# Hybrid transformer block: two attention kinds, gated projections, top-2 mixture of experts

A Trainium2 kernel in Tile, and a series of changes to it. Each change is traced through the code, then its result is given.

The kernel runs two kinds of attention, gated projections with a router, and a mixture of 32 experts on 1024 tokens. Apart from the router's, the products of `z2_chunk`, `branches`, `out_proj` and the experts run as three float32r matmuls on a high and a low part. `stage_moe` walks the experts: weight pieces arrive by DMA in `mraw` tiles, the Scalar engine writes `mhi`, the Vector or GpSimd engine writes `mlo`, and the Tensor engine multiplies them with the transposed token rows `XT` or, for `w2`, with the transposed gate products `GT`. Three `X` buffers receive gathered token rows in rotation, and results are scattered to `ys`; rows beyond the 96 slots of an expert are handled in `overflow`. Semaphores are derived from tracked tile accesses, and each tag of each pool has a fixed number of slots that tiles take at their first write and return after their last access.

## The inputs

The reference program's inputs, by name, type and shape:

~~~text
x: float32 [1, 1024, 1024]
g_mix: float32 [1, 1024]
w_in: float32 [1, 1024, 5128]
b_fgate: float32 [1, 8]
b_gate: float32 [1, 2048]
lam_q1: float32 [1, 64]
lam_k1: float32 [1, 64]
lam_q2: float32 [1, 64]
lam_k2: float32 [1, 64]
g_subln: float32 [1, 128]
w_pa: float32 [1, 512, 1024]
w_pb: float32 [1, 512, 1024]
w_o: float32 [1, 1024, 1024]
g_moe: float32 [1, 1024]
w_group: float32 [1, 1024, 4]
b_group: float32 [1, 4]
w_expert: float32 [1, 1024, 32]
b_expert: float32 [1, 4, 8]
w1: float32 [1, 32, 1024, 512]
w3: float32 [1, 32, 1024, 512]
w2: float32 [1, 32, 512, 1024]
g_final: float32 [1024]
~~~

## The kernel

This version passes the check below. Parts that the changes do not touch are left out, as marked.

~~~python
import math
from contextlib import ExitStack
import concourse.bass as bass
import concourse.tile as tile
from concourse import mybir
from concourse._compat import with_exitstack
F32 = mybir.dt.float32
F32R = mybir.dt.float32r
BF16 = mybir.dt.bfloat16
I32 = mybir.dt.int32
AF = mybir.ActivationFunctionType
OP = mybir.AluOpType
AX = mybir.AxisListType
PSUM = bass.MemoryType.PSUM
S = 1024
D = 1024
NT = S // 128
KC = D // 128
FOX_H = 8
DIFF_H = 4
N_EXP = 32
N_GRP = 4
PER_GRP = 8
D_EXP = 512
EPS = 1e-6
NEG = -1e30
LAM_INIT = 0.8 - 0.6 * math.exp(0.0)
C_FQ, C_FK, C_FV, C_FF = 0, 512, 1024, 1536
C_DQ, C_DK, C_DV, C_G = 1544, 2056, 2568, 3080
CAP = 96
N_OVF = 21
PAD_ID = 4096.0
def f32(ap):
    return ap.bitcast(F32)
def split(nc, hi, lo, src, scale=None):
    if scale is None:
        nc.scalar.activation(hi, src, AF.Copy)
        nc.vector.tensor_tensor(lo, src, f32(hi), op=OP.subtract)
    else:
        nc.scalar.activation(hi, src, AF.Copy, scale=scale)
        nc.vector.scalar_tensor_tensor(lo, src, scale, f32(hi), op0=OP.mult, op1=OP.subtract)
class Block:
    def __init__(self, ctx, tc, a):
        self.ctx, self.tc, self.nc, self.a = ctx, tc, tc.nc, a
        self.dbg = {}
    def pool(self, st, name, bufs=1, **kw):
        return st.enter_context(self.tc.tile_pool(name=name, bufs=bufs, reuse_waits="tile", **kw))
    def dram(self, name, shape, dt):
        return self.tc.dram_tile(shape, dt, name=name)
    def constants(self):
        nc, a = self.nc, self.a
        c = self.cst = self.pool(self.ctx, "cst")
        jp = c.tile([128, 128], I32, name="jp")
        nc.gpsimd.iota(jp, pattern=[[1, 128]], base=0, channel_multiplier=-1)
        self.ident = c.tile([128, 128], F32, name="ident")
        nc.vector.tensor_scalar(self.ident, jp, 0.0, None, op0=OP.is_equal)
        self.identb = c.tile([128, 128], BF16, name="identb")
        nc.vector.tensor_scalar(self.identb, jp, 0.0, None, op0=OP.is_equal)
        self.cmask = c.tile([128, 128], BF16, name="cmask")
        nc.vector.tensor_scalar(self.cmask, jp, 0.0, NEG, op0=OP.is_gt, op1=OP.mult)
        self.before = c.tile([128, 128], BF16, name="before")
        nc.vector.tensor_scalar(self.before, jp, 0.0, None, op0=OP.is_gt)
        self.onesb = c.tile([128, 128], BF16, name="onesb")
        nc.vector.memset(self.onesb, 1.0)
        self.ones1 = c.tile([128, 1], F32, name="ones1")
        nc.vector.memset(self.ones1, 1.0)
        self.mhalf = c.tile([128, 8], F32, name="mhalf")
        nc.vector.memset(self.mhalf, -0.5)
        self.bgate = c.tile([128, 16], F32, name="bgate")
        with nc.allow_non_contiguous_dma(reason="bias column"):
            nc.sync.dma_start(self.bgate, a["b_gate"][0].rearrange("(c p) -> p c", p=128))
            self.gsub = c.tile([128, 1], F32, name="gsub")
            nc.sync.dma_start(self.gsub, a["g_subln"][0].rearrange("(p o) -> p o", o=1))
        nc.vector.tensor_scalar(self.gsub, self.gsub, 1.0 - LAM_INIT, None, op0=OP.mult)
        self.bff = c.tile([128, FOX_H], F32, name="bff")
        nc.sync.dma_start(self.bff, self.bcast(a["b_fgate"]))
        lt = c.tile([128, 4, 64], F32, name="lt")
        for i, n in enumerate(("lam_q1", "lam_k1", "lam_q2", "lam_k2")):
            nc.sync.dma_start(lt[:, i], self.bcast(a[n]))
        ls = c.tile([128, 4], F32, name="ls")
# ... lines 81 to 84 left out
        self.nlam = c.tile([128, 1], F32, name="nlam")
        nc.vector.tensor_sub(self.nlam, ls[:, 3:4], ls[:, 2:3])
        nc.vector.tensor_scalar(self.nlam, self.nlam, LAM_INIT, None, op0=OP.subtract)
    def bcast(self, ap, n=128):
        ap = ap if len(ap.shape) == 1 else ap.rearrange(
            " ".join("abcd"[:len(ap.shape)]) + " -> (" + " ".join("abcd"[:len(ap.shape)]) + ")")
        return bass.AP(tensor=ap.tensor, offset=ap.offset, ap=[[0, n], [1, ap.shape[0]]])
    def rstd(self, pool, ss, n, tag):
        nc = self.nc
        m = pool.tile([128, 1], F32, name=tag + "m")
        nc.vector.tensor_scalar(m, ss, 1.0 / n, EPS, op0=OP.mult, op1=OP.add)
        r = pool.tile([128, 1], F32, name=tag + "r")
        nc.gpsimd.tensor_tensor(r, m, self.mhalf[:, 0:1], op=OP.pow)
        return r
    def stage_z1(self):
# ... lines 100 to 102 left out
        self.ffall = self.cst.tile([128, NT, FOX_H], F32, name="ffall")
        with ExitStack() as st:
# ... lines 105 to 108 left out
            gm = gp.tile([128, D], F32, name="gm")
            W = {}
            def load_w(c):
                c0, w = ((C_FV, 256), (C_FV + 256, 264), (C_DV, 256), (C_DV + 256, 256))[c]
                raw = wp.tile([128, KC, 264], F32, name="wraw")
                hi = wp.tile([128, KC, 264], F32R, name="whi")
                lo = wp.tile([128, KC, 264], F32R, name="wlo")
                src = a["w_in"][0].rearrange("(c p) n -> p c n", p=128)
                for k in range(0, KC, 4):
                    nc.sync.dma_start(raw[:, k:k + 4, :w], src[:, k:k + 4, c0:c0 + w])
                    split(nc, hi[:, k:k + 4, :w], lo[:, k:k + 4, :w], raw[:, k:k + 4, :w])
                W[c] = hi, lo, w
            def norm(t):
                xt = xp.tile([128, D], F32, name="xt")
# ... lines 123 to 125 left out
                h = xp.tile([128, D], F32, name="h")
                ss = xp.tile([128, 1], F32, name="ss")
# ... lines 128 to 130 left out
                for k in range(0, KC, 4):
                    ps = pp.tile([128, 4, 128], F32, name="pt")
# ... lines 133 to 136 left out
            def values(c, t):
                hi, lo, w = W[c]
                ps = pp.tile([128, 264], F32, name="pv")
# ... lines 140 to 145 left out
                vs = xp.tile([128, 512], F32R, name="vs", bufs=3)
# ... lines 147 to 165 left out
    def stage_forget(self):
        nc = self.nc
        self.fscr = self.dram("fscr", [FOX_H, S], F32)
        with ExitStack() as st:
# ... lines 170 to 173 left out
            ab = p.tile([128, n], F32, name="ab")
# ... lines 175 to 177 left out
            lf = p.tile([128, n], F32, name="lf")
            nc.vector.scalar_tensor_tensor(lf, x, 0.0, ab, op0=OP.min, op1=OP.subtract)
            st_ = p.tile([128, NT, 64], F32R, name="lfs")
# ... lines 181 to 184 left out
            ji = p.tile([128, S], I32, name="ji")
            nc.gpsimd.iota(ji, pattern=[[1, S]], base=0, channel_multiplier=-1)
            tri = p.tile([128, S], F32R, name="tri")
            nc.vector.tensor_scalar(tri, ji, 0.0, None, op0=OP.is_ge)
            ps = pp.tile([64, S], F32, name="pf")
# ... lines 190 to 195 left out
            t1 = p.tile([8, S], F32, name="t1")
# ... lines 197 to 199 left out
    def z2_setup(self, st):
        self.qscr_f = self.dram("qscr_f", [FOX_H, 128, S], F32)
        self.kscr_f = self.dram("kscr_f", [FOX_H, 128, S], F32)
        self.qscr_d = self.dram("qscr_d", [2 * DIFF_H, 128, S], F32)
        self.kscr_d = self.dram("kscr_d", [2 * DIFF_H, 128, S], F32)
        self.gscr = self.dram("gscr", [2 * D, S], F32)
        p = self.pool(st, "ht", side="right")
        self.hT = [p.tile([128, KC, S], F32R, name=f"ht{i}") for i in range(2)]
        self.wzp = self.pool(st, "wz", 2, side="right")
        self.szp = self.pool(st, "sz", 2, side="right")
        self.ppz = self.pool(st, "pz2", 2, space=PSUM)
    def z2_chunk(self, c0, kind, scr, j):
        nc = self.nc
        src = self.a["w_in"][0].rearrange("(c p) n -> p c n", p=128)
        raw = self.wzp.tile([128, KC, 128], F32, name="zraw")
        hi = self.wzp.tile([128, KC, 128], F32R, name="zhi")
        lo = self.wzp.tile([128, KC, 128], F32R, name="zlo")
# ... lines 217 to 219 left out
        for hb in range(2):
            tk = slice(hb * 512, (hb + 1) * 512)
            ps = self.ppz.tile([128, 512], F32, name="pz")
            for k in range(KC):
                nc.tensor.matmul(ps, hi[:, k], self.hT[0][:, k, tk], start=(k == 0), stop=False)
                nc.tensor.matmul(ps, hi[:, k], self.hT[1][:, k, tk], start=False, stop=False)
                nc.tensor.matmul(ps, lo[:, k], self.hT[0][:, k, tk], start=False, stop=(k == KC - 1))
            sh = self.szp.tile([128, 512], F32, name="sh")
            if kind == "g":
                nc.scalar.activation(sh, ps, AF.Sigmoid, bias=self.bgate[:, j:j + 1])
                nc.sync.dma_start(scr[j * 128:(j + 1) * 128, tk], sh)
            else:
                sl = self.szp.tile([128, 512], F32, name="sl")
                split(nc, sh.bitcast(F32R), sl.bitcast(F32R), ps, 0.125 if kind == "q" else None)
                for i in range(2):
                    nc.sync.dma_start(scr[j + i, 0:64, tk], sh[64 * i:64 * i + 64])
                    nc.sync.dma_start(scr[j + i, 64:128, tk], sl[64 * i:64 * i + 64])
    def z2_qk(self, cq, ck, qs, ks):
        for j in range(4):
            self.z2_chunk(cq + 128 * j, "q", qs, 2 * j)
            self.z2_chunk(ck + 128 * j, "k", ks, 2 * j)
    def z2_gates(self):
        for j in range(16):
            self.z2_chunk(C_G + 128 * j, "g", self.gscr, j)
    def att_setup(self, st):
# ... lines 245 to 253 left out
        self.op = self.pool(st, "oo", 2)
        self.pps = self.pool(st, "ps", 3, space=PSUM)
        self.ppt = self.pool(st, "pt", 2, space=PSUM)
        self.ppo = self.pool(st, "po", 1, space=PSUM)
    def scores(self, Q, Qx, K, i, bias, mask):
        nc = self.nc
        qs = slice(i % 4 * 128, (i % 4 + 1) * 128)
        n = (i + 1) * 128
        t = self.tp.tile([128, S], F32, name="te")
        nm = None
        for c0 in range(0, n, 512):
            w = min(512, max(256, n - c0))
            v = min(512, n - c0)
            ps = self.pps.tile([128, 512], F32, name="ps")
            diag = mask and c0 <= i * 128 < c0 + 512
            nc.tensor.matmul(ps[:, :w], Q[:, qs], K[:, c0:c0 + w], start=True, stop=False)
            nc.tensor.matmul(ps[:, :w], Qx[:, qs], K[:, c0:c0 + w], start=False, stop=not diag)
            if diag:
                nc.tensor.matmul(ps[:, i * 128 - c0:n - c0], self.identb, self.cmask, start=False, stop=True)
            m = self.sp.tile([128, 1], F32, name="nm")
            nc.vector.tensor_tensor_reduce(out=t[:, c0:c0 + v], in0=ps[:, :v], in1=bias[:, c0:c0 + v], scale=-1.0,
                                           scalar=3.0e38 if nm is None else nm, op0=OP.add, op1=OP.min, accum_out=m)
            nm = m
        rs = self.sp.tile([128, 1], F32, name="rs")
        nc.scalar.activation(t[:, :n], t[:, :n], AF.Exp, scale=-1.0, bias=nm, accum_out=rs)
        return t, rs
    def pt_tiles(self, i):
        PT = [[self.ptp.tile([128, 4, 256], F32R, name=f"PT{s}") for _ in range(0, i + 2, 4)] for s in range(2)]
        for s in range(2):
            self.nc.gpsimd.memset(f32(PT[s][(i + 1) // 4][:, (i + 1) % 4, 0:128]), 0.0)
        return PT
    def probs_T(self, e, i, PT):
        nc = self.nc
        q0 = (i % 2) * 128
        for b in range(0, i + 1, 4):
            m = min(4, i + 1 - b)
            ps = self.ppt.tile([128, 4, 128], F32, name="pt")
            for j in range(m):
                nc.tensor.transpose(ps[:, j], e[:, (b + j) * 128:(b + j + 1) * 128], self.ident)
            split(nc, PT[0][b // 4][:, :m, q0:q0 + 128], PT[1][b // 4][:, :m, q0:q0 + 128], ps[:, :m])
    def row_bcast(self, ps, col, m):
        for b in range(4):
            self.nc.tensor.transpose(ps[:m, b * 128:(b + 1) * 128], col[:, b:b + 1].to_broadcast([128, m]), self.ident)
    def load_k(self, ks, h, hb):
        n = (hb + 1) * 512
        k = self.kp.tile([128, S], F32R, name="kk")
        self.nc.sync.dma_start(f32(k[:, :n]), ks[h, :, :n])
        return k
    def load_q(self, qs, h, hb):
        nc = self.nc
        c = slice(hb * 512, (hb + 1) * 512)
        q = self.qp.tile([128, 512], F32R, name="qq")
        nc.sync.dma_start(f32(q), qs[h, :, c])
        x = self.qp.tile([128, 512], F32R, name="qq")
        nc.sync.dma_start(f32(x[0:64]), qs[h, 64:128, c])
        nc.sync.dma_start(f32(x[64:128]), qs[h, 0:64, c])
        return q, x
    def store_o(self, row, m, hb, o32):
        nc = self.nc
        hi = self.op.tile([128, 512], F32R, name="ohi")
        lo = self.op.tile([128, 512], F32R, name="olo")
        split(nc, hi[:m], lo[:m], o32)
        for s, x in ((0, hi), (1, lo)):
            nc.sync.dma_start(self.oscr[s][row:row + m, hb * 512:(hb + 1) * 512], f32(x[:m]))
    def fox_head(self, h):
        nc = self.nc
        K = self.load_k(self.kscr_f, h, 1)
        nF = self.bp.tile([128, S], F32, name="nF")
        nc.sync.dma_start(nF, self.bcast(self.fscr[h]))
        V = None
        for hb in range(2):
            Q, Qx = self.load_q(self.qscr_f, h, hb)
            if V is None:
                V = self.vp.tile([128, NT, 128], F32R, name="v")
                nc.sync.dma_start(f32(V), self.vscr_f.rearrange("(b p) h d -> p b h d", p=128)[:, :, h])
            po = self.ppo.tile([128, 512], F32, name="po")
            rsum = self.sp.tile([128, 4], F32, name="rsum")
            for g in range(2):
                i0 = 4 * hb + 2 * g
                PT = self.pt_tiles(i0)
# ... lines 334 to 341 left out
            pr = self.ppt.tile([128, 512], F32, name="pt")
            self.row_bcast(pr, rsum, 64)
            t = self.op.tile([128, 512], F32, name="ot", bufs=1)
            nc.scalar.activation(t[0:64], po[64:128], AF.Copy)
            nc.vector.tensor_add(t[0:64], po[0:64], t[0:64])
            nc.vector.tensor_mul(t[0:64], pr[0:64], t[0:64])
            self.store_o(h * 64, 64, hb, t[0:64])
    def diff_bias(self):
        nc = self.nc
        self.bscr = self.dram("bscr", [DIFF_H, 128, S], F32)
        with ExitStack() as st:
            p = self.pool(st, "db")
            di = p.tile([128, S], I32, name="di")
            nc.gpsimd.iota(di, pattern=[[1, S]], base=-(S - 128), channel_multiplier=-1)
            dist = p.tile([128, S], F32, name="dist")
            nc.vector.tensor_copy(dist, di)
            nc.scalar.activation(dist, dist, AF.Abs)
            nc.vector.memset(dist[0:64, S - 64:], -NEG)
            b = p.tile([128, S], F32, name="db")
            for h in range(DIFF_H):
                nc.vector.tensor_scalar(b, dist, -(2.0 ** (-8.0 / DIFF_H * (h + 1))), None, op0=OP.mult)
                nc.sync.dma_start(self.bscr[h], b)
    def diff_head(self, h):
        nc = self.nc
        K = [self.load_k(self.kscr_d, 2 * h + c, 1) for c in range(2)]
        bias = self.bp.tile([128, S], F32, name="nF")
        nc.sync.dma_start(bias, self.bscr[h])
        V = None
        for hb in range(2):
            Q = [self.load_q(self.qscr_d, 2 * h + c, hb) for c in range(2)]
            if V is None:
                V = []
                for s in range(2):
                    V.append(self.vp.tile([128, NT, 128], F32R, name="v"))
                    nc.sync.dma_start(f32(V[s]), self.vscr_d.rearrange("(b p) h d -> p b h d", p=128)
                                      [:, :, h, s * 128:(s + 1) * 128])
            po = self.ppo.tile([128, 512], F32, name="po")
            rsum = self.sp.tile([128, 4], F32, name="rsum")
            for g in range(2):
                i0 = 4 * hb + 2 * g
                PT = self.pt_tiles(i0)
                for i in (i0, i0 + 1):
                    n = (i + 1) * 128
                    (e1, r1), (e2, r2) = [self.scores(*Q[c], K[c], i, bias[:, S - n:], False) for c in range(2)]
                    cf = self.sp.tile([128, 1], F32, name="cf")
                    nc.vector.reciprocal(cf, r2)
# ... lines 388 to 395 left out
            sq = self.op.tile([128, 512], F32, name="sq", bufs=1)
            nc.scalar.activation(sq, po, AF.Square)
            pr = self.ppt.tile([128, 512], F32, name="pt")
            for b in range(4):
                nc.tensor.matmul(pr[:, b:b + 1], sq[:, b * 128:(b + 1) * 128], self.ones1, start=True, stop=True)
            ms = self.sp.tile([128, 4], F32, name="ms")
            nc.vector.scalar_tensor_tensor(ms, pr[:, 0:4], 1.0 / 128, rsum, op0=OP.mult, op1=OP.add)
            rc = self.sp.tile([128, 4], F32, name="rc")
            nc.gpsimd.tensor_tensor(rc, ms, self.mhalf[:, 0:4], op=OP.pow)
            pr2 = self.ppt.tile([128, 512], F32, name="pt")
            self.row_bcast(pr2, rc, 128)
            rb = self.op.tile([128, 512], F32, name="rb", bufs=1)
            nc.scalar.activation(rb, pr2, AF.Copy)
            t = self.op.tile([128, 512], F32, name="ot", bufs=1)
            nc.vector.scalar_tensor_tensor(t, po, self.gsub, rb, op0=OP.mult, op1=OP.mult)
            self.store_o(512 + h * 128, 128, hb, t)
    def proj_setup(self, sa, sb):
# ... lines 413 to 417 left out
        self.tpp = self.pool(sa, "tpp", 2)
        self.rpsum = self.pool(sb, "ppt", 1, space=PSUM)
        self.ppj = self.pool(sb, "ppj", 2, space=PSUM)
        wop = self.pool(sb, "wo", 1, side="right")
        self.wo = [wop.tile([128, KC, D], F32R, name=f"wo{s}") for s in range(2)]
# ... lines 423 to 426 left out
        self.gmoe = cp.tile([128, D], F32, name="gmoe")
        nc.sync.dma_start(self.gmoe, self.bcast(a["g_moe"]))
        wr = self.wroute = cp.tile([128, KC, N_GRP + N_EXP], F32, name="wr")
        nc.sync.dma_start(wr[:, :, 0:N_GRP], a["w_group"][0].rearrange("(c p) n -> p c n", p=128))
        nc.sync.dma_start(wr[:, :, N_GRP:], a["w_expert"][0].rearrange("(c p) n -> p c n", p=128))
        br = self.broute = cp.tile([128, N_GRP + N_EXP], F32, name="br")
        nc.sync.dma_start(br[:, 0:N_GRP], self.bcast(a["b_group"]))
        nc.sync.dma_start(br[:, N_GRP:], self.bcast(a["b_expert"]))
    def load_wo(self, j):
        nc = self.nc
        raw = self.wpp.tile([128, KC, 128], F32, name="praw")
        n = slice(j * 128, (j + 1) * 128)
        nc.sync.dma_start(raw, self.a["w_o"][0].rearrange("(c p) n -> p c n", p=128)[:, :, n])
        split(nc, self.wo[0][:, :, n], self.wo[1][:, :, n], raw)
    def branches(self, hb):
        nc, a = self.nc, self.a
        tk = slice(hb * 512, (hb + 1) * 512)
        O = [self.opp.tile([128, KC, 512], F32R, name=f"o{s}") for s in range(2)]
# ... lines 445 to 448 left out
        Y = self.Y = [self.yp.tile([128, KC, 512], F32R, name=f"y{s}") for s in range(2)]
        for j in range(KC):
            n = slice(j * 128, (j + 1) * 128)
            raw = self.wpp.tile([128, KC, 128], F32, name="praw")
            hi = self.wpp.tile([128, KC, 128], F32R, name="phi")
            lo = self.wpp.tile([128, KC, 128], F32R, name="plo")
            nc.sync.dma_start(raw[:, 0:4], a["w_pa"][0].rearrange("(c p) n -> p c n", p=128)[:, :, n])
            nc.sync.dma_start(raw[:, 4:8], a["w_pb"][0].rearrange("(c p) n -> p c n", p=128)[:, :, n])
            split(nc, hi, lo, raw)
            g = self.tpp.tile([128, 2, 512], F32, name="g")
            for b in range(2):
                nc.sync.dma_start(g[:, b], self.gscr[b * D + j * 128:b * D + (j + 1) * 128, tk])
            for b in range(2):
                ps = self.ppj.tile([128, 512], F32, name="pab")
                for k in range(4 * b, 4 * b + 4):
                    nc.tensor.matmul(ps, hi[:, k], O[0][:, k], start=(k == 4 * b), stop=False)
                    nc.tensor.matmul(ps, hi[:, k], O[1][:, k], start=False, stop=False)
                    nc.tensor.matmul(ps, lo[:, k], O[0][:, k], start=False, stop=(k == 4 * b + 3))
                nc.vector.tensor_mul(g[:, b], ps, g[:, b])
            nc.vector.tensor_add(g[:, 0], g[:, 0], g[:, 1])
# ... lines 469 to 471 left out
    def out_proj(self, t):
# ... lines 473 to 476 left out
        xt = self.xpp.tile([128, D], F32, name="x2t")
        nc.sync.dma_start(xt, a["x"][0, rows])
        for nh in range(2):
            n = slice(nh * 512, (nh + 1) * 512)
            ps = self.ppj.tile([128, 512], F32, name="pyo")
            for k in range(KC):
                nc.tensor.matmul(ps, Y[0][:, k, q], wo[0][:, k, n], start=(k == 0), stop=False)
                nc.tensor.matmul(ps, Y[0][:, k, q], wo[1][:, k, n], start=False, stop=False)
                nc.tensor.matmul(ps, Y[1][:, k, q], wo[0][:, k, n], start=False, stop=(k == KC - 1))
            nc.vector.tensor_add(xt[:, n], ps, xt[:, n])
        nc.sync.dma_start(self.x2[rows], xt)
        h = self.xpp.tile([128, D], F32, name="h2t")
        ss = self.xpp.tile([128, 1], F32, name="ss2")
# ... lines 490 to 493 left out
        hT = self.xpp.tile([128, KC, 128], F32, name="h2T", bufs=1)
        for k in range(0, KC, 4):
            pt = self.ppj.tile([128, 4, 128], F32, name="pht")
            for j in range(4):
                nc.tensor.transpose(pt[:, j], h[:, (k + j) * 128:(k + j + 1) * 128], self.ident)
            nc.scalar.activation(hT[:, k:k + 4], pt, AF.Copy)
        pl = self.rpsum.tile([128, N_GRP + N_EXP], F32, name="pl")
        for k in range(KC):
            nc.tensor.matmul(pl, hT[:, k], self.wroute[:, k], start=(k == 0), stop=(k == KC - 1))
        lg = self.xpp.tile([128, N_GRP + N_EXP], F32, name="lg")
        nc.vector.tensor_add(lg, pl, self.broute)
        self.route_tile(t, lg)
    def route_setup(self):
        nc = self.nc
        p = self.rp = self.pool(self.ctx, "route")
        self.tbl = self.dram("tbl", [N_EXP * CAP, 2], F32)
        self.tbl_o = self.dram("tbl_o", [N_OVF * CAP, 2], F32)
        fill = p.tile([32, CAP, 2], F32, name="fill")
        nc.vector.memset(fill[:, :, 0], PAD_ID)
        nc.vector.memset(fill[:, :, 1], 0.0)
        flat = fill.rearrange("p a b -> p (a b)")
        nc.sync.dma_start(self.tbl.rearrange("(e s) c -> e (s c)", e=N_EXP), flat)
        nc.sync.dma_start(self.tbl_o.rearrange("(e s) c -> e (s c)", e=N_OVF), flat[:N_OVF])
        self.io32 = p.tile([128, 32], F32, name="io32")
        nc.gpsimd.iota(self.io32, pattern=[[1, 32]], base=0, channel_multiplier=0, allow_small_or_imprecise_dtypes=True)
        self.tok2 = p.tile([128, NT, 2], F32, name="tok2")
        nc.gpsimd.iota(self.tok2, pattern=[[128, NT], [S, 2]], base=0, channel_multiplier=1,
                       allow_small_or_imprecise_dtypes=True)
        self.pos = p.tile([128, NT, 2], F32, name="pos")
        self.eid = p.tile([128, NT, 2], F32, name="eid")
        self.rec = p.tile([128, NT, 2, 2], F32, name="rec")
        self.prev = p.tile([128, NT + 1, 32], BF16, name="prev")
# ... lines 526 to 528 left out
        self.gfin = p.tile([128, D], F32, name="gfin")
        nc.sync.dma_start(self.gfin, self.bcast(self.a["g_final"]))
    def first_max(self, p, x, n, tag):
        nc = self.nc
        mx = p.tile([128, 1], F32, name=tag + "x")
        nc.vector.reduce_max(mx, x, axis=AX.X)
        c = p.tile([128, 32], F32, name=tag + "c")
        nc.vector.tensor_scalar(c[:, :n], x, mx, -1000.0, op0=OP.is_equal, op1=OP.mult)
        nc.vector.tensor_add(c[:, :n], c[:, :n], self.io32[:, :n])
        mi = p.tile([128, 1], F32, name=tag + "i")
        nc.vector.tensor_reduce(mi, c[:, :n], axis=AX.X, op=OP.min)
        return mx, mi, c
    def route_tile(self, t, lg):
        nc, p = self.nc, self.rwork
        gl, el = lg[:, 0:4], lg[:, 4:36]
        gm, gi, gc = self.first_max(p, gl, 4, "g")
        ngm = p.tile([128, 1], F32, name="ngm")
        nc.vector.tensor_scalar(ngm, gm, -1.0, None, op0=OP.mult)
        ge = p.tile([128, 4], F32, name="ge")
        gs = p.tile([128, 1], F32, name="gs")
        nc.scalar.activation(ge, gl, AF.Exp, bias=ngm, accum_out=gs)
        pen = p.tile([128, 4], F32, name="pen")
        nc.vector.tensor_scalar(pen, gc[:, 0:4], gi, NEG, op0=OP.not_equal, op1=OP.mult)
        em = p.tile([128, 4, 8], F32, name="em")
# ... lines 553 to 556 left out
        for k in range(2):
            mx, mi, c = self.first_max(p, x, 32, f"e{k}")
            o = p.tile([128, 32], F32, name=f"oh{k}")
            nc.vector.tensor_scalar(o, c, mi, None, op0=OP.is_equal)
            nc.vector.tensor_scalar(self.eid[:, t, k:k + 1], mi, 1000.0, None, op0=OP.add)
            v.append(mx)
            oh.append(o)
            if k == 0:
                x2 = p.tile([128, 32], F32, name="em2")
                nc.vector.scalar_tensor_tensor(x2, o, NEG, x, op0=OP.mult, op1=OP.add)
                x = x2
        nv = p.tile([128, 1], F32, name="nv")
        nc.vector.tensor_scalar(nv, v[0], -1.0, None, op0=OP.mult)
        e2 = p.tile([128, 1], F32, name="e2")
        nc.scalar.activation(e2, v[1], AF.Exp, bias=nv)
        den = p.tile([128, 1], F32, name="den")
# ... lines 573 to 575 left out
        sel = p.tile([128, 32], BF16, name="sel")
        nc.vector.tensor_add(sel, oh[0], oh[1])
        pp = self.rpsum.tile([128, 32], F32, name="pp")
        nc.tensor.matmul(pp, self.before, sel, start=True, stop=False)
        nc.tensor.matmul(pp, self.onesb, self.prev[:, t], start=False, stop=True)
        nc.vector.tensor_add(self.prev[:, t + 1], self.prev[:, t], sel)
        for k in range(2):
            j = p.tile([128, 32], F32, name="junk")
            nc.vector.scalar_tensor_tensor(j, pp, 1.0, oh[k], op0=OP.mult, op1=OP.mult,
                                           accum_out=self.pos[:, t, k:k + 1])
        sl = p.tile([128, 2], F32, name="sl")
        nc.vector.scalar_tensor_tensor(sl, self.eid[:, t], float(CAP), self.pos[:, t], op0=OP.mult, op1=OP.add)
        ov = p.tile([128, 2], F32, name="ov")
        nc.vector.tensor_scalar(ov, self.pos[:, t], float(CAP), 1.0e6, op0=OP.is_ge, op1=OP.mult)
        si = p.tile([128, 2], I32, name="si")
        nc.vector.tensor_add(si, sl, ov)
        for k in range(2):
            nc.gpsimd.indirect_dma_start(out=self.tbl, out_offset=bass.IndirectOffsetOnAxis(ap=si[:, k:k + 1], axis=0),
                                         in_=self.rec[:, t, k], in_offset=None,
                                         bounds_check=N_EXP * CAP - 1, oob_is_err=False)
    def slots(self, p, pp, tbl, ne, tag):
        nc = self.nc
        raw = p.tile([32, CAP, 2], F32, name=tag + "raw")
        nc.sync.dma_start(raw[:ne].rearrange("p a b -> p (a b)"), tbl.rearrange("(e s) c -> e (s c)", e=ne))
        ps = pp.tile([128, 2, 32], F32, name="mpt")
        for c in range(2):
            nc.tensor.transpose(ps[:CAP, c, :ne], raw[:ne, :, c], self.ident[:ne, :ne])
        yi = p.tile([CAP, 32], I32, name=tag + "y")
        nc.vector.tensor_copy(yi[:, :ne], ps[:CAP, 0, :ne])
        gi = p.tile([CAP, 32], I32, name=tag + "g")
        fi = p.tile([CAP, 32], F32, name=tag + "f")
        nc.vector.tensor_scalar(fi[:, :ne], ps[:CAP, 0, :ne], float(S), -float(S), op0=OP.is_ge, op1=OP.mult)
        nc.vector.tensor_add(gi[:, :ne], ps[:CAP, 0, :ne], fi[:, :ne])
        w = p.tile([CAP, 32], F32, name=tag + "w")
        nc.vector.tensor_copy(w[:, :ne], ps[:CAP, 1, :ne])
        return gi, yi, w
    def overflow_slots(self, p, pp):
        nc = self.nc
        ps = pp.tile([128, 32], F32, name="mpt")
        nc.tensor.matmul(ps, self.onesb, self.prev[:, NT], start=True, stop=True)
        cnt = p.tile([128, 32], F32, name="cnt")
        nc.vector.tensor_copy(cnt, ps)
        nb = p.tile([128, 32], F32, name="nb")
        nc.vector.tensor_scalar(nb, cnt, float(CAP), None, op0=OP.is_gt)
        for m in range(2, (S - 1) // CAP + 1):
            nc.vector.scalar_tensor_tensor(nb, cnt, float(CAP * m), nb, op0=OP.is_gt, op1=OP.add)
        inc = nb
        for s in (1, 2, 4, 8, 16):
            nx = p.tile([128, 32], F32, name=f"inc{s}")
            nc.vector.tensor_copy(nx[:, :s], inc[:, :s])
            nc.vector.tensor_add(nx[:, s:], inc[:, s:], inc[:, :32 - s])
            inc = nx
        ob = p.tile([128, 32], F32, name="ob")
        nc.vector.tensor_sub(ob, inc, nb)
        bl = p.tile([1, N_OVF + 1], F32, name="bl")
        j = p.tile([128, 32], F32, name="oj")
        j1 = p.tile([1, 32], F32, name="oj1")
        for b in range(N_OVF):
            nc.vector.tensor_scalar(j1, inc[0:1], float(b), None, op0=OP.is_le)
            nc.vector.reduce_sum(bl[:, b:b + 1], j1, axis=AX.X)
        nc.vector.tensor_scalar(bl[:, :N_OVF], bl[:, :N_OVF], float(N_EXP - 1), None, op0=OP.min)
        nc.vector.tensor_copy(bl[:, N_OVF:], inc[0:1, 31:32])
        self.blk = p.tile([1, N_OVF + 1], I32, name="blk")
        nc.vector.tensor_copy(self.blk, bl)
        oo = p.tile([128, NT, 2], F32, name="oo_")
        for t in range(NT):
            for k in range(2):
                nc.vector.scalar_tensor_tensor(j, self.io32, self.eid[:, t, k:k + 1], ob, op0=OP.is_equal, op1=OP.mult,
                                               accum_out=oo[:, t, k:k + 1])
        nc.vector.scalar_tensor_tensor(oo, oo, float(CAP), self.pos, op0=OP.mult, op1=OP.add)
        big = p.tile([128, NT, 2], F32, name="big")
        nc.vector.tensor_scalar(big, self.pos, float(CAP), 1.0e6, op0=OP.is_lt, op1=OP.mult)
        nc.vector.tensor_add(oo, oo, big)
        oi = p.tile([128, NT, 2], I32, name="oi")
        nc.vector.tensor_scalar(oi, oo, -float(CAP), None, op0=OP.add)
        return oi
    def overflow_scatter(self, oi):
        nc = self.nc
        for t in range(NT):
            for k in range(2):
                nc.gpsimd.indirect_dma_start(
                    out=self.tbl_o, out_offset=bass.IndirectOffsetOnAxis(ap=oi[:, t, k:k + 1], axis=0),
                    in_=self.rec[:, t, k], in_offset=None, bounds_check=N_OVF * CAP - 1, oob_is_err=False)
    def expert_piece(self, e, i):
        wi, s = divmod(i, 2)
        shape = [128, 4, D_EXP] if wi < 2 else [128, 2, D]
        raw = self.wr.tile([128, 2 * D], F32, name="mraw").rearrange("p (k n) -> p k n", k=shape[1])
        src = self.a[("w1", "w3", "w2")[wi]][0, e].rearrange("(c p) n -> p c n", p=128)
        self.nc.sync.dma_start(raw, src[:, s * shape[1]:(s + 1) * shape[1]])
        return raw, shape
    def expert_split(self, raw, shape, i):
        nc = self.nc
        out = []
        for c in range(2):
            h = shape[1] // 2
            src = raw[:, c * h:(c + 1) * h]
            hi = self.wh.tile([128, D], F32R, name="mhi").rearrange("p (k n) -> p k n", k=h)
            lo = self.wh.tile([128, D], F32R, name="mlo").rearrange("p (k n) -> p k n", k=h)
            nc.scalar.activation(hi, src, AF.Copy)
            if i % 3 == 2:
                nc.gpsimd.tensor_tensor(lo, src, f32(hi), op=OP.subtract)
            else:
                nc.vector.tensor_tensor(lo, src, f32(hi), op=OP.subtract)
            out += [(hi[:, j], lo[:, j]) for j in range(h)]
        return out
    def expert_gather(self, X, gi):
        self.nc.gpsimd.indirect_dma_start(out=X, out_offset=None, in_=self.h2,
                                          in_offset=bass.IndirectOffsetOnAxis(ap=gi, axis=0),
                                          bounds_check=S - 1, oob_is_err=False)
    def expert_x(self, X):
        nc = self.nc
        XT = [self.xp.tile([128, KC, CAP], F32R, name=f"XT{s}") for s in range(2)]
        for k in range(0, KC, 4):
            pt = self.pt.tile([128, 4, CAP], F32, name="mpt")
            for j in range(4):
                nc.tensor.transpose(pt[:, j], X[:, (k + j) * 128:(k + j + 1) * 128], self.ident[:CAP, :CAP])
            split(nc, XT[0][:, k:k + 4], XT[1][:, k:k + 4], pt)
        return XT
    def expert_up(self, XT, w):
        nc = self.nc
        ab = []
        for m in range(2):
            ps = self.pab.tile([CAP, D_EXP], F32, name=f"m{m}")
            for s in range(2):
                for j in range(4):
                    k = 4 * s + j
                    hi, lo = w[2 * m + s][j]
                    nc.tensor.matmul(ps, XT[0][:, k], hi, start=(k == 0), stop=False)
                    nc.tensor.matmul(ps, XT[0][:, k], lo, start=False, stop=False)
                    nc.tensor.matmul(ps, XT[1][:, k], hi, start=False, stop=(k == KC - 1))
            ab.append(ps)
        g = self.xp.tile([CAP, D_EXP], F32, name="mg")
        nc.scalar.activation(g, ab[0], AF.Silu)
        nc.vector.tensor_mul(g, ab[1], g)
        return g
    def expert_down(self, g, w, wt, yi):
        nc = self.nc
        GT = [self.xp.tile([128, 4, CAP], F32R, name=f"GT{s}") for s in range(2)]
        pt = self.pt.tile([128, 4, CAP], F32, name="mpt")
        for j in range(4):
            nc.tensor.transpose(pt[:, j], g[:, j * 128:(j + 1) * 128], self.ident[:CAP, :CAP])
        split(nc, GT[0], GT[1], pt)
        y = self.xp.tile([CAP, D], F32, name="my")
        for n in range(2):
            ps = self.py.tile([CAP, 512], F32, name="mpy")
            nn = slice(n * 512, (n + 1) * 512)
            for k in range(4):
                hi, lo = w[4 + k // 2][k % 2]
                nc.tensor.matmul(ps, GT[0][:, k], hi[:, nn], start=(k == 0), stop=False)
                nc.tensor.matmul(ps, GT[0][:, k], lo[:, nn], start=False, stop=False)
                nc.tensor.matmul(ps, GT[1][:, k], hi[:, nn], start=False, stop=(k == 3))
            nc.scalar.activation(y[:, nn], ps, AF.Copy, scale=wt)
        nc.gpsimd.indirect_dma_start(out=self.ys, out_offset=bass.IndirectOffsetOnAxis(ap=yi, axis=0),
                                     in_=y, in_offset=None, bounds_check=2 * S - 1, oob_is_err=False)
    def moe_pools(self, st, deep):
        self.wh = self.pool(st, "mwh", 10 if deep else 12)
        self.xp = self.pool(st, "mx", 2 if deep else 1)
        self.pt = self.pool(st, "mpt", 2, space=PSUM)
        self.pab = self.pool(st, "mpab", 2, space=PSUM)
        self.py = self.pool(st, "mpy", 2, space=PSUM)
    def moe_prefetch(self, st):
        self.wr = self.pool(st, "mwr", 8)
        self.pieces = {(e, i): self.expert_piece(e, i) for e, i in [(0, i) for i in range(6)] + [(1, 0), (1, 1)]}
    def stage_moe(self, st):
        nc, a = self.nc, self.a
        self.ys = self.dram("ys", [2 * S, D], F32)
        XB = 3
        p = self.pool(st, "moe")
        X = [p.tile([CAP, D], F32, name=f"X{i}") for i in range(XB)]
        for i in range(XB):
            nc.gpsimd.memset(X[i], 0.0)
        self.moe_pools(st, True)
        psl = self.pt
        gi, yi, wt = self.slots(p, psl, self.tbl, N_EXP, "s")
        for e in range(XB - 1):
            self.expert_gather(X[e], gi[:, e:e + 1])
        XT = self.expert_x(X[0])
        for e in range(N_EXP):
            if e + 1 < N_EXP:
                for i in range(6):
                    if (e + 1, i) not in self.pieces:
                        self.pieces[e + 1, i] = self.expert_piece(e + 1, i)
            nxt = self.expert_x(X[(e + 1) % XB]) if e + 1 < N_EXP else None
            if e + XB - 1 < N_EXP:
                n = e + XB - 1
                self.expert_gather(X[n % XB], gi[:, n:n + 1])
            w = [self.expert_split(*self.pieces.pop((e, i)), i) for i in range(6)]
            g = self.expert_up(XT, w)
            self.expert_down(g, w, wt[:, e:e + 1], yi[:, e:e + 1])
            XT = nxt
        self.oslots = self.overflow_slots(self.rp, psl)
        self.final(lambda: self.wr.tile([128, 2 * D], F32, name="mraw"))
    def overflow(self):
        nc, tc = self.nc, self.tc
        n = nc.values_load(self.blk[0:1, N_OVF:N_OVF + 1], min_val=0, max_val=N_OVF)
        with tc.If(n > 0), ExitStack() as st:
            self.overflow_scatter(self.oslots)
            self.wr = self.pool(st, "owr", 2)
            self.moe_pools(st, False)
            X = self.xp.tile([CAP, D], F32, name="oX")
            with tc.For_i(0, n) as i:
                nc.gpsimd.memset(X, 0.0)
                rec = self.xp.tile([CAP, 2], F32, name="orec")
                nc.sync.dma_start(rec, self.tbl_o[bass.ds(i * CAP, CAP)])
                gy = self.xp.tile([CAP, 2], I32, name="ogy")
                fi = self.xp.tile([CAP, 1], F32, name="ofi")
                nc.vector.tensor_scalar(fi, rec[:, 0:1], float(S), -float(S), op0=OP.is_ge, op1=OP.mult)
                nc.vector.tensor_add(gy[:, 0:1], rec[:, 0:1], fi)
                nc.vector.tensor_copy(gy[:, 1:2], rec[:, 0:1])
                self.expert_gather(X, gy[:, 0:1])
                e = nc.values_load(self.blk[0:1, bass.ds(i, 1)], engines=[mybir.EngineType.SP],
                                   min_val=0, max_val=N_EXP - 1)
                w = [self.expert_split(*self.expert_piece(e, j), j) for j in range(6)]
                XT = self.expert_x(X)
                g = self.expert_up(XT, w)
                self.expert_down(g, w, rec[:, 1:2], gy[:, 1:2])
            p = self.pool(st, "ofin", 5)
            self.final(lambda: p.tile([128, 2 * D], F32, name="ofin"))
    def final(self, tile):
        nc, a = self.nc, self.a
        gf = self.gfin
        X2 = []
        for t in range(0, NT, 2):
            x = tile()
            nc.sync.dma_start(x.rearrange("p (t d) -> p t d", t=2),
                              self.x2[t * 128:(t + 2) * 128].rearrange("(t p) d -> p t d", p=128))
            X2 += [x[:, :D], x[:, D:]]
            if len(X2) == 4:
                self.final_tiles(X2, t - 2, tile)
                X2 = []
    def final_tiles(self, X2, t0, tile):
        nc, a = self.nc, self.a
        for j, xt in enumerate(X2):
# ... lines 809 to 813 left out
            ss = self.rp.tile([128, 1], F32, name="ssf", bufs=2)
# ... lines 815 to 848 left out
def hybrid_block_kernel(ctx: ExitStack, tc: tile.TileContext, **a):
    Block(ctx, tc, a).run()
_INS = ['x', 'g_mix', 'w_in', 'b_fgate', 'b_gate', 'lam_q1', 'lam_k1', 'lam_q2', 'lam_k2', 'g_subln',
        'w_pa', 'w_pb', 'w_o', 'g_moe', 'w_group', 'b_group', 'w_expert', 'b_expert', 'w1', 'w3', 'w2', 'g_final']
def kernel(**inputs):
# ... lines 854 to 857 left out
    from concourse.bass_utils import run_bass_kernel_spmd as _run
    nc = _bacc.Bacc("TRN2", target_bir_lowering=False, num_devices=1)
    arrays, args = {}, {}
    for name in _INS:
        v = _np.ascontiguousarray(inputs[name])
        arrays[f"in_{name}_dram"] = v
        args[name] = nc.dram_tensor(f"in_{name}_dram", v.shape, _mybir.dt.from_np(v.dtype), kind="ExternalInput").ap()
    args["out"] = nc.dram_tensor("out_dram", (1, S, D), F32, kind="ExternalOutput").ap()
    with _tile.TileContext(nc) as tc:
        hybrid_block_kernel(tc, **args)
    r = _run(nc, [arrays], core_ids=[0])
    return r.results[0]["out_dram"]
~~~

## The check

Each version is built for the chip and then run in the instruction-level simulator with its race detector on. The run must end, and the outputs must be finite and agree with the reference within bounds. A version can fail by a data race (a PSUM bank conflict among them), a semaphore race, a deadlock, NaN or inf, wrong values, a read of memory that it has not written, or a refusal by the build. The simulator fills memory that was never written with NaN and refuses most reads of bytes that still belong to an earlier tile. Tile gives a tile its slot at its first write; tiles of one tag take their slots in the order in which the code first writes them, while other ready work may be reordered; a deadlock over slots is found when the kernel is built.

## Change 1, to the kernel above

~~~diff
--- before.py
+++ after.py
@@ -597,7 +597,7 @@
         nc = self.nc
         raw = p.tile([32, CAP, 2], F32, name=tag + "raw")
         nc.sync.dma_start(raw[:ne].rearrange("p a b -> p (a b)"), tbl.rearrange("(e s) c -> e (s c)", e=ne))
-        ps = pp.tile([128, 2, 32], F32, name="mpt")
+        ps = pp.tile([128, 2, 32], F32, name="psl")
         for c in range(2):
             nc.tensor.transpose(ps[:CAP, c, :ne], raw[:ne, :, c], self.ident[:ne, :ne])
         yi = p.tile([CAP, 32], I32, name=tag + "y")
@@ -611,7 +611,7 @@
         return gi, yi, w
     def overflow_slots(self, p, pp):
         nc = self.nc
-        ps = pp.tile([128, 32], F32, name="mpt")
+        ps = pp.tile([128, 32], F32, name="psl")
         nc.tensor.matmul(ps, self.onesb, self.prev[:, NT], start=True, stop=True)
         cnt = p.tile([128, 32], F32, name="cnt")
         nc.vector.tensor_copy(cnt, ps)
@@ -665,19 +665,14 @@
         return raw, shape
     def expert_split(self, raw, shape, i):
         nc = self.nc
-        out = []
-        for c in range(2):
-            h = shape[1] // 2
-            src = raw[:, c * h:(c + 1) * h]
-            hi = self.wh.tile([128, D], F32R, name="mhi").rearrange("p (k n) -> p k n", k=h)
-            lo = self.wh.tile([128, D], F32R, name="mlo").rearrange("p (k n) -> p k n", k=h)
-            nc.scalar.activation(hi, src, AF.Copy)
-            if i % 3 == 2:
-                nc.gpsimd.tensor_tensor(lo, src, f32(hi), op=OP.subtract)
-            else:
-                nc.vector.tensor_tensor(lo, src, f32(hi), op=OP.subtract)
-            out += [(hi[:, j], lo[:, j]) for j in range(h)]
-        return out
+        hi = self.wh.tile(shape, F32R, name="mhi")
+        lo = self.wh.tile(shape, F32R, name="mlo")
+        nc.scalar.activation(hi, raw, AF.Copy)
+        if i % 3 == 2:
+            nc.gpsimd.tensor_tensor(lo, raw, f32(hi), op=OP.subtract)
+        else:
+            nc.vector.tensor_tensor(lo, raw, f32(hi), op=OP.subtract)
+        return hi, lo
     def expert_gather(self, X, gi):
         self.nc.gpsimd.indirect_dma_start(out=X, out_offset=None, in_=self.h2,
                                           in_offset=bass.IndirectOffsetOnAxis(ap=gi, axis=0),
@@ -697,12 +692,12 @@
         for m in range(2):
             ps = self.pab.tile([CAP, D_EXP], F32, name=f"m{m}")
             for s in range(2):
+                hi, lo = w[2 * m + s]
                 for j in range(4):
                     k = 4 * s + j
-                    hi, lo = w[2 * m + s][j]
-                    nc.tensor.matmul(ps, XT[0][:, k], hi, start=(k == 0), stop=False)
-                    nc.tensor.matmul(ps, XT[0][:, k], lo, start=False, stop=False)
-                    nc.tensor.matmul(ps, XT[1][:, k], hi, start=False, stop=(k == KC - 1))
+                    nc.tensor.matmul(ps, XT[0][:, k], hi[:, j], start=(k == 0), stop=False)
+                    nc.tensor.matmul(ps, XT[0][:, k], lo[:, j], start=False, stop=False)
+                    nc.tensor.matmul(ps, XT[1][:, k], hi[:, j], start=False, stop=(k == KC - 1))
             ab.append(ps)
         g = self.xp.tile([CAP, D_EXP], F32, name="mg")
         nc.scalar.activation(g, ab[0], AF.Silu)
@@ -720,18 +715,19 @@
             ps = self.py.tile([CAP, 512], F32, name="mpy")
             nn = slice(n * 512, (n + 1) * 512)
             for k in range(4):
-                hi, lo = w[4 + k // 2][k % 2]
-                nc.tensor.matmul(ps, GT[0][:, k], hi[:, nn], start=(k == 0), stop=False)
-                nc.tensor.matmul(ps, GT[0][:, k], lo[:, nn], start=False, stop=False)
-                nc.tensor.matmul(ps, GT[1][:, k], hi[:, nn], start=False, stop=(k == 3))
+                hi, lo = w[4 + k // 2]
+                j = k % 2
+                nc.tensor.matmul(ps, GT[0][:, k], hi[:, j, nn], start=(k == 0), stop=False)
+                nc.tensor.matmul(ps, GT[0][:, k], lo[:, j, nn], start=False, stop=False)
+                nc.tensor.matmul(ps, GT[1][:, k], hi[:, j, nn], start=False, stop=(k == 3))
             nc.scalar.activation(y[:, nn], ps, AF.Copy, scale=wt)
         nc.gpsimd.indirect_dma_start(out=self.ys, out_offset=bass.IndirectOffsetOnAxis(ap=yi, axis=0),
                                      in_=y, in_offset=None, bounds_check=2 * S - 1, oob_is_err=False)
     def moe_pools(self, st, deep):
-        self.wh = self.pool(st, "mwh", 10 if deep else 12)
+        self.wh = self.pool(st, "mwh", 5 if deep else 6)
         self.xp = self.pool(st, "mx", 2 if deep else 1)
         self.pt = self.pool(st, "mpt", 2, space=PSUM)
-        self.pab = self.pool(st, "mpab", 2, space=PSUM)
+        self.pab = self.pool(st, "mpab", 1, space=PSUM)
         self.py = self.pool(st, "mpy", 2, space=PSUM)
     def moe_prefetch(self, st):
         self.wr = self.pool(st, "mwr", 8)
@@ -744,25 +740,23 @@
         X = [p.tile([CAP, D], F32, name=f"X{i}") for i in range(XB)]
         for i in range(XB):
             nc.gpsimd.memset(X[i], 0.0)
+        psl = self.pool(st, "psl", 1, space=PSUM)
         self.moe_pools(st, True)
-        psl = self.pt
         gi, yi, wt = self.slots(p, psl, self.tbl, N_EXP, "s")
         for e in range(XB - 1):
             self.expert_gather(X[e], gi[:, e:e + 1])
-        XT = self.expert_x(X[0])
         for e in range(N_EXP):
             if e + 1 < N_EXP:
                 for i in range(6):
                     if (e + 1, i) not in self.pieces:
                         self.pieces[e + 1, i] = self.expert_piece(e + 1, i)
-            nxt = self.expert_x(X[(e + 1) % XB]) if e + 1 < N_EXP else None
+            XT = self.expert_x(X[e % XB])
             if e + XB - 1 < N_EXP:
                 n = e + XB - 1
                 self.expert_gather(X[n % XB], gi[:, n:n + 1])
             w = [self.expert_split(*self.pieces.pop((e, i)), i) for i in range(6)]
             g = self.expert_up(XT, w)
             self.expert_down(g, w, wt[:, e:e + 1], yi[:, e:e + 1])
-            XT = nxt
         self.oslots = self.overflow_slots(self.rp, psl)
         self.final(lambda: self.wr.tile([128, 2 * D], F32, name="mraw"))
     def overflow(self):
~~~

The change splits each expert weight piece into one whole `mhi` and `mlo`, halves the `mwh` count, gives `mpab` one buffer, adds a `psl` PSUM pool, and builds `XT` in its own iteration. Two things are to be checked: whether the sixth split of an expert can get its slot from matmuls that need no later split, and whether `X[e % XB]` holds expert `e`'s rows when `expert_x` reads it.

Each expert now writes six `mhi` and six `mlo` tiles, and `mwh` gives each tag five slots in `stage_moe`. The sixth takes the slot of piece 0, which twelve matmuls read: `m = 0`, `s = 0`, four `j` times three. They need piece 0, the `XT` written before the splits, and the single `m0` bank, last read by the preceding expert's `Silu`. None of them needs a later split, so they can be scheduled ahead of the sixth. Pieces 0 to 4 of the next expert wait for pieces 1 to 5 of this one, whose matmuls need no split of the next expert. In `overflow` six slots hold all six pieces, so `expert_x(X)` may follow the splits.

`X[0]` and `X[1]` are gathered before the loop, and iteration `e` gathers expert `e + 2` after its own `expert_x`. Expert `e`'s rows are therefore written before iteration `e`. The next write to that buffer is the gather of expert `e + 3` in iteration `e + 1`, which the tracked read of `X[e % XB]` holds back.

PSUM needs two banks for `mpt`, one each for `m0` and `m1`, two for `mpy` and one for `psl`: seven of eight.

Verdict: it passes the check.

Result: the version passed the check.

## Change 2, to the kernel above

~~~diff
--- before.py
+++ after.py
@@ -755,14 +755,13 @@
                 for i in range(6):
                     if (e + 1, i) not in self.pieces:
                         self.pieces[e + 1, i] = self.expert_piece(e + 1, i)
-            nxt = self.expert_x(X[(e + 1) % XB]) if e + 1 < N_EXP else None
+            XT = self.expert_x(X[e % XB])
             if e + XB - 1 < N_EXP:
                 n = e + XB - 1
                 self.expert_gather(X[n % XB], gi[:, n:n + 1])
             w = [self.expert_split(*self.pieces.pop((e, i)), i) for i in range(6)]
             g = self.expert_up(XT, w)
             self.expert_down(g, w, wt[:, e:e + 1], yi[:, e:e + 1])
-            XT = nxt
         self.oslots = self.overflow_slots(self.rp, psl)
         self.final(lambda: self.wr.tile([128, 2 * D], F32, name="mraw"))
     def overflow(self):
~~~

The change builds `XT` for expert `e` inside iteration `e` instead of one iteration ahead, and leaves the `expert_x(X[0])` call before the loop in place. Two things are to be checked: whether the `XT0` and `XT1` tiles written before the loop give their slots back with no matmul reading them, and whether `X[e % XB]` holds expert `e`'s rows when `expert_x` reads it.

`mx` has two buffers in `stage_moe`, so `XT0` and `XT1` have two slots each. The pair from `expert_x(X[0])` before the loop is written by two `split` calls, and the only reads of its `XT0` are the two subtractions inside them. A tile returns its slot after its last access, whichever engine makes it, so this pair is free once the subtractions end. Expert 0's pair takes the second slot, expert 1's pair the one given back, and expert 2's pair waits for expert 0's matmuls, which need nothing later.

Before the loop `X[0]` and `X[1]` are gathered. Iteration 0 gathers into `X[2]`, and the first later write to `X[0]` is expert 3's gather in iteration 1. Both reads of `X[0]` as expert 0 precede it. From expert 2 on, `X[e % XB]` is filled two iterations ahead, and any refill comes in iteration `e + 1`, after its read.

`XT` still precedes the splits, so the eleventh `mhi` half gets its slot from matmuls `k = 0` and `k = 1` of `m = 0`.

Verdict: it passes the check.

Result: the version passed the check.

## Change 3, to the kernel above

~~~diff
--- before.py
+++ after.py
@@ -728,10 +728,10 @@
         nc.gpsimd.indirect_dma_start(out=self.ys, out_offset=bass.IndirectOffsetOnAxis(ap=yi, axis=0),
                                      in_=y, in_offset=None, bounds_check=2 * S - 1, oob_is_err=False)
     def moe_pools(self, st, deep):
-        self.wh = self.pool(st, "mwh", 10 if deep else 12)
+        self.wh = self.pool(st, "mwh", 5 if deep else 6)
         self.xp = self.pool(st, "mx", 2 if deep else 1)
         self.pt = self.pool(st, "mpt", 2, space=PSUM)
-        self.pab = self.pool(st, "mpab", 2, space=PSUM)
+        self.pab = self.pool(st, "mpab", 1, space=PSUM)
         self.py = self.pool(st, "mpy", 2, space=PSUM)
     def moe_prefetch(self, st):
         self.wr = self.pool(st, "mwr", 8)
~~~

The change lowers the `mwh` buffers from 10 and 12 to 5 and 6, and those of `mpab` from 2 to 1, while `expert_split` still makes twelve half-piece pairs per expert. Two things are to be checked: whether the seventh `mhi` in `overflow` can get a slot although `expert_x(X)` is written after all splits, and whether five slots let `stage_moe` reach the matmuls that release them.

In `overflow` the twelve half pieces meet six slots per tag. The seventh, piece 3 with `c = 0`, needs the slot of the first half, read by the matmuls `k = 0` and `k = 1` of `m = 0`. These need `XT`, and `expert_x(X)` is written after the splits. The written order of first writes holds within one tag; `mpt`, `XT0` and `XT1` are other tags, and `expert_x` reads only the gathered `X` and `self.ident`. It is ready work and can be scheduled before the seventh split. The four halves of `w1` then come free through `m = 0`, and those of `w3` through `m = 1`.

In `stage_moe` there are five slots, and `XT` is made one iteration ahead. The sixth half waits for the first, whose matmuls need `XT` and the `m0` bank that the preceding expert's `Silu` has read. Counted from 0, halves 5 to 8 follow the `m = 0` matmuls, and halves 9 to 11 follow `m = 1`. `expert_down` holds only the four halves of `w2`, which fit five slots, so every wait points to earlier work.

Verdict: it passes the check.

Result: the version passed the check.

## Change 4, on top of change 1

~~~diff
--- before.py
+++ after.py
@@ -740,8 +740,8 @@
         X = [p.tile([CAP, D], F32, name=f"X{i}") for i in range(XB)]
         for i in range(XB):
             nc.gpsimd.memset(X[i], 0.0)
-        psl = self.pool(st, "psl", 1, space=PSUM)
         self.moe_pools(st, True)
+        psl = self.pt
         gi, yi, wt = self.slots(p, psl, self.tbl, N_EXP, "s")
         for e in range(XB - 1):
             self.expert_gather(X[e], gi[:, e:e + 1])
~~~

The change drops the separate `psl` PSUM pool and takes the tiles named `psl` from `self.pt`, the two-buffer pool `mpt`. Two things are to be checked: whether the tags `mpt`, `psl`, `m0`, `m1` and `mpy` together fit the eight PSUM banks, and whether the `psl` tiles of `slots` and `overflow_slots` each get a slot with no live tile in it.

With `psl = self.pt`, pool `mpt` has two tags of two buffers each. Its largest tile, [128, 4, CAP] in F32, takes 1536 bytes per partition, and a `psl` tile of `slots` takes 256; each is padded to one bank. That makes four banks for `mpt` and `psl`, one each for `m0` and `m1`, and two for `mpy`. The sum is eight, and the Trainium skill's page "PSUM — Partial Sum Buffer" gives eight banks of 2 KiB. The pools of `moe_pools` in the original kernel also occupied eight: two, four and two. In `overflow` no `psl` tile is taken from the pool, so six suffice there.

Only two `psl` tiles are ever made, and the tag has two slots. `slots` takes one: two transposes write `ps[:CAP, c, :ne]`, and four Vector instructions read just that range. `overflow_slots` takes the other after the expert loop: one matmul with `start=True` writes all 32 columns, and `tensor_copy(cnt, ps)` reads them. Neither waits for a slot, and neither shares a slot with the `mpt` tiles of `expert_x`.

Verdict: it passes the check.

Result: the version passed the check.

## Change 5, on top of change 1

~~~diff
--- before.py
+++ after.py
@@ -611,7 +611,7 @@
         return gi, yi, w
     def overflow_slots(self, p, pp):
         nc = self.nc
-        ps = pp.tile([128, 32], F32, name="psl")
+        ps = pp.tile([128, 32], F32, name="mpt")
         nc.tensor.matmul(ps, self.onesb, self.prev[:, NT], start=True, stop=True)
         cnt = p.tile([128, 32], F32, name="cnt")
         nc.vector.tensor_copy(cnt, ps)
~~~

The change renames the PSUM tile in `overflow_slots` from `psl` to `mpt`, while the tile still comes from the one-buffer pool `psl`. Two things are to be checked: whether pool `psl` with two tags fits the eight PSUM banks beside `mpt`, `mpab` and `mpy`, and whether the tag `mpt` in pool `psl` stays separate from the same tag in `self.pt`.

In the version it starts from, pool `psl` holds one tag with one buffer. Now `slots` makes a tile `psl` there and `overflow_slots` a tile `mpt`, so the pool has two tags of one bank each. Beside it stand two banks for `mpt` of `self.pt`, one each for `m0` and `m1`, and two for `mpy`. Two, two, two and two make eight, which is the number of banks per partition.

The tile in `overflow_slots` comes from `pp.tile([128, 32], F32, name="mpt")`, and the call `self.overflow_slots(self.rp, psl)` binds `pp` to pool `psl`. The tiles of `expert_x` and `expert_down` come from `self.pt.tile(...)`. Slots belong to a tag within a pool, so the equal names refer to separate slots, and the one-bank slot never competes with the experts' transposes.

That slot has a single tenant. One matmul with `start=True, stop=True` writes all 32 columns on 128 partitions, and `nc.vector.tensor_copy(cnt, ps)` reads what it wrote. The tag `psl` likewise serves only the tile of `slots`, so neither waits.

Verdict: it passes the check.

Result: the version passed the check.
